# A change to a kernel

A Trainium2 kernel in raw Bass. Each change is traced through the code before it is run; then its result is given, and at the end why.

## The inputs

From the reference program:

~~~python
D_MODEL = 2048
BATCH = 1
SEQ = 512
DEPTH = 2
DEC_BATCH = 8
DEC_SEQ = 8
PAST_LEN = 2048
PAGE_SIZE = 128
D_A = D_MODEL // 2
HD_A = 64
N_Q_A = D_A // HD_A
N_KV_A = 4
GROUP_A = N_Q_A // N_KV_A
WINDOW = 128
D_B = D_MODEL // 2
DK_B = 128
DV_B = 128
H_B = D_B // DV_B
D_QKV_B = 2 * H_B * DK_B + H_B * DV_B
DN_CONV = 4
DN_CHUNK = 64
D_C = D_MODEL
CF_CONV = 31
N_EVEN = (DEPTH + 1) // 2
N_ODD = DEPTH // 2
D_IN_EVEN = N_Q_A * HD_A + 2 * N_KV_A * HD_A + D_A + D_QKV_B + 2 * H_B + D_B
D_IN_ODD = 3 * D_C
EPS = 1e-6
kernel_name = 'hybrid_swa_gdn_conformer_step'
_drawn_inputs = setup_inputs
def setup_inputs(seed: int = 0) -> dict:
    key = jax.random.key(seed)
    ks = jax.random.split(key, 24)
    f32 = jnp.float32
    def nrm(k, shape, scale):
        return jax.random.normal(k, shape, f32) * scale
    buf = min(WINDOW, PAST_LEN)
    dt = jnp.exp(jax.random.uniform(ks[12], (N_EVEN, H_B), f32, math.log(1e-3), math.log(1e-1)))
    return {
        'x_prompt': nrm(ks[0], (BATCH, SEQ, D_MODEL), 1.0),
        'x_sample': nrm(ks[1], (DEC_BATCH, DEC_SEQ, D_MODEL), 1.0),
        'cache_win_k': nrm(ks[2], (N_EVEN, DEC_BATCH, buf, N_KV_A, HD_A), 1.0),
        'cache_win_v': nrm(ks[3], (N_EVEN, DEC_BATCH, buf, N_KV_A, HD_A), 1.0),
        'state_dn': nrm(ks[4], (N_EVEN, DEC_BATCH, H_B, DK_B, DV_B), 0.1),
        'state_dn_conv': nrm(ks[5], (N_EVEN, DEC_BATCH, DN_CONV - 1, D_QKV_B), 1.0),
        'state_cf_conv': nrm(ks[6], (N_ODD, DEC_BATCH, CF_CONV - 1, D_C), 1.0),
        'norm_gain': 1.0 + nrm(ks[7], (DEPTH, D_MODEL), 0.02),
        'w_in_even': nrm(ks[8], (N_EVEN, D_MODEL, D_IN_EVEN), D_MODEL ** -0.5),
        'w_out_even': nrm(ks[9], (N_EVEN, D_A + D_B, D_MODEL), (D_A + D_B) ** -0.5),
        'attn_sinks': nrm(ks[10], (N_EVEN, N_Q_A), 0.5),
        'dn_conv_w': nrm(ks[11], (N_EVEN, DN_CONV, D_QKV_B), DN_CONV ** -0.5),
        'dn_a_log': jnp.log(jax.random.uniform(ks[13], (N_EVEN, H_B), f32, 1.0, 16.0)),
        'dn_dt_bias': dt + jnp.log(-jnp.expm1(-dt)),
        'dn_norm_gain': 1.0 + nrm(ks[14], (N_EVEN, DV_B), 0.02),
        'w_in_odd': nrm(ks[15], (N_ODD, D_MODEL, D_IN_ODD), D_MODEL ** -0.5),
        'w_out_odd': nrm(ks[16], (N_ODD, D_C, D_MODEL), D_C ** -0.5),
        'cf_conv_w': nrm(ks[17], (N_ODD, CF_CONV, D_C), CF_CONV ** -0.5),
        'cf_conv_b': nrm(ks[18], (N_ODD, D_C), 0.02),
        'cf_ln_gain': 1.0 + nrm(ks[19], (N_ODD, D_C), 0.02),
        'cf_ln_bias': nrm(ks[20], (N_ODD, D_C), 0.02),
        'final_norm_gain': 1.0 + nrm(ks[21], (D_MODEL,), 0.02),
    }
def setup_inputs(seed=0):
    import zlib
    import numpy as np
    out = dict(_drawn_inputs(seed))
    spreads = {}
    factors = {'attn_sinks': 32.622,
     'dn_norm_gain': 7.064,
     'cf_conv_b': 4.439,
     'cf_ln_gain': 31.198,
     'cf_ln_bias': 30.246,
     'final_norm_gain': 7.609}
    for name, (base, spread) in spreads.items():
        noise = np.random.default_rng([zlib.crc32(name.encode()), seed]).standard_normal(out[name].shape)
        drawn = base * np.exp(spread * noise) if base else spread * noise
        out[name] = jnp.asarray(drawn.astype(out[name].dtype))
    for name, factor in factors.items():
        out[name] = (out[name] * factor).astype(out[name].dtype)
    return out
~~~

## The kernel

This version passes the check below. Parts that the changes do not touch are left out, as marked.

~~~python
from contextlib import ExitStack
import numpy as np
import concourse.bass as bass
from concourse import mybir
F32 = mybir.dt.float32
F32R = mybir.dt.float32r
ALU = mybir.AluOpType
ACT = mybir.ActivationFunctionType
AX_X = mybir.AxisListType.X
P = 128
D = 2048
KT = D // P
# ... lines 13 to 15 left out
NS = NB * NT
HP, HS = SEQ // 2, NS // 2
HALF = HP + HS
TOK = 2 * HALF
H = 8
W = 128
EPS = 1e-6
# ... lines 23 to 28 left out
N_HEAD, N_KV, N_Q, N_ZA = 1, 1 + 4 * H, 5 + 4 * H, 13 + 4 * H
# ... lines 30 to 32 left out
N_OUT1 = N_Z1 + KT
N_TILES = N_OUT1 + KT
C_ID, C_TRI, C_ONE = 0, 128, 256
# ... lines 36 to 46 left out
P_G0, P_G1, P_GF = 0, 16, 32
# ... lines 48 to 55 left out
N_PARAM = P_SINKS + 1
# ... lines 57 to 59 left out
    def at(self, name, it=0):
# ... lines 61 to 122 left out
def by_slot(order, after):
    plan, last = {}, 0
    for n in order:
        last = max(last, _at[after[n]])
# ... lines 127 to 148 left out
NORM_START, NORM_VG, NORM_LN, NORM_END = 0, 1, 3, 4
SUMS_START, SUMS_VG, SUMS_MEAN, SUMS_LN, SUMS_END = 1, 2, 4, 5, 6
# ... lines 151 to 156 stand in the diff
    return (c // 2) * HALF + (c % 2) * P
def hybrid_step(nc, x, wt, w_ab, const, param, dn_prev, state_in, k_cache, v_cache, cf_prev,
                y, win_k, win_v, dn_out, dnc_out, cf_out, cfs_out, swk_out, swv_out, sdn_out):
    x1_dram = nc.dram_tensor("x1_scratch", (KT, P, TOK), F32, kind="Internal").ap()
    g_dram = nc.dram_tensor("gate_rows", (H, SEQ), F32, kind="Internal").ap()
    with ExitStack() as ctx:
        def sb(name, shape, dt=F32):
            return ctx.enter_context(nc.sbuf_tensor(name, shape, dt))
        def sem(name):
            return ctx.enter_context(nc.semaphore(name))
        act_hi = sb("act_hi", [P, KT, TOK], F32R)
        act_lo = sb("act_lo", [P, KT, TOK], F32R)
        full = sb("full", [P, KT, TOK])
# ... lines 170 to 173 left out
        par = sb("par", [P, N_PARAM])
        small = sb("small", [P, 464])
        arena = sb("arena", [P, 12076])
        acc = ctx.enter_context(nc.psum_tensor("acc", [P, 2, 2, 512], F32))
        gp = ctx.enter_context(nc.psum_tensor("gp", [P, 4, 512], F32))
        ident, tri, ones = cst[:, C_ID:C_ID + P], cst[:, C_TRI:C_TRI + P], cst[:, C_ONE:C_ONE + P]
# ... lines 180 to 186 left out
        def bank4(lo, n=1):
# ... lines 188 to 227 left out
        on = fa[:, 3584:4096].rearrange("p (c t) -> p c t", t=P)
# ... lines 229 to 263 left out
        w_used = sem("w_used")
        acc_free = [sem("acc_free0"), sem("acc_free1")]
        ahi_done, alo_even, alo_odd = sem("ahi_done"), sem("alo_even"), sem("alo_odd")
        scaled, sq_used = sem("scaled"), sem("sq_used")
        sq_done, sq_summed = sem("sq_done"), sem("sq_summed")
        ones_set = sem("ones_set")
        norm_sum, var_ready, root = sem("norm_sum"), sem("var_ready"), sem("root")
        half_done, half_added = sem("half_done"), sem("half_added")
        root_wide, root_out = sem("root_wide"), sem("root_out")
# ... lines 273 to 285 left out
        gated, halved = sem("gated"), sem("halved")
# ... lines 287 to 304 left out
        fin_stored = sem("fin_stored")
# ... lines 306 to 350 left out
        sqb = [arena[:, 0:TOK], arena[:, TOK:2 * TOK]]
        res = [arena[:, 2 * TOK:3 * TOK], arena[:, 3 * TOK:4 * TOK]]
        ssq, rstd = arena[:, 4 * TOK:5 * TOK], arena[:, 5 * TOK:6 * TOK]
        rstd_ps = mean_ps = gp[:, 0:2, 0:HALF]
# ... lines 355 to 359 left out
        prod = [arena[:, o + 8 * TOK + i * SEQ:o + 8 * TOK + (i + 1) * SEQ] for i in range(3)]
        pacc = arena[:, o + 8 * TOK + 3 * SEQ:o + 8 * TOK + 4 * SEQ]
        c_odd = arena[:, o + 8 * TOK + 4 * SEQ:o + 8 * TOK + 4 * SEQ + NS]
        tg = [arena[:, 3 * TOK:4 * TOK], arena[:, o + TOK:o + 2 * TOK]]
        csum = ssq
        ms6, r6, one_col = tiny(6), tiny(6), tiny(1)
# ... lines 366 to 371 stand in the diff
        assert ZRING * TOK <= 6 * TOK + 2 * SEQ
        def acc_of(s):
# ... lines 374 to 379 stand in the diff
            return ap.unsqueeze(1).to_broadcast([ap.shape[0], g, ap.shape[1]])
        @block.sync
        def _(sp):
            def weights(n):
                for half in range(2):
                    sp.wait_ge(wlo_done, 2 * (n - N_HEAD) + half - 1)
                    sp.dma_start(w_raw[:, half, :], wt[n - N_HEAD, :, half * 1024:(half + 1) * 1024]) \
                        .then_inc(raw_in[half], 16)
            def first_weights(half):
                sp.dma_start(w_raw[:, half, :], wt[0, :, half * 1024:(half + 1) * 1024]).then_inc(raw_in[half], 16)
            first_weights(0)
            sp.dma_start(par[:, P_G0:P_G0 + KT], param[:, P_G0:P_G0 + KT]).then_inc(gain_in, 16)
            for i in range(8):
                sp.dma_start(full[:, 2 * i:2 * i + 2, :], x[2 * i:2 * i + 2].rearrange("k p t -> p k t")) \
                    .then_inc(x_in[i], 16)
                if i == 1:
                    sp.dma_start(wab, w_ab.rearrange("p (k c) -> p k c", c=32)).then_inc(wab_in, 16)
                if i == 2:
                    first_weights(1)
                if i == 4:
                    sp.dma_start(par[:, P_G1:N_PARAM], param[:, P_G1:N_PARAM]).then_inc(par_in, 16)
            sp.dma_start(ident, const[:, C_ID:C_ID + P]).then_inc(ident_in, 16)
            weights(N_HEAD + 1)
            sp.dma_start(cst[:, C_TRI:N_CONST], const[:, C_TRI:N_CONST]).then_inc(cst_in, 16)
            sp.dma_start(dnc[:, :, 1:9, :], dn_prev).then_inc(prev_in, 16)
            for n in range(N_HEAD + 2, N_Q):
                weights(n)
            def sampled_state(h):
                if h == 0:
                    sp.wait_ge(dve_h.sem, dve_h.at("y", H - 1))
                    sp.wait_ge(state_out, 16 * H)
                    sp.wait_ge(dnc_stored, 16)
# ... lines 412 to 422 left out
            for s in sdn_stored:
                sp.wait_ge(s, 16 * (H // 4))
            sp.wait_ge(ys_done, 1)
            sp.dma_start(kc, k_cache.rearrange("r p b t -> p r b t")).then_inc(kc_in, 16)
            sp.dma_start(vc, v_cache.rearrange("p (b d) -> p b d", b=NB)).then_inc(vc_in, 16)
            for n in range(N_ZA + 1, N_OUT0):
                weights(n)
            def out_section(n0, source):
                weights(n0)
                weights(n0 + 1)
                if n0 == N_OUT0:
                    sp.wait_ge(gated, 1)
                    sp.wait_ge(out_small, 16 * n_small)
                    sp.wait_ge(vnew_stored, 32)
                else:
                    sp.wait_ge(acc_free[0], N_VG // 2 + 1 + KT)
                    sp.wait_ge(x1_stored, 16 * X1_STORES)
                for j in range(2):
                    sp.dma_start(res[j], source[j]).then_inc(res_in[j], 16)
                for i in range(0, KT // 2 - 1):
                    for j in range(2):
                        weights(2 * i + (n0 + 2 + j))
                        sp.wait_ge(acc_free[1 - j], i + ((n0 + j) // 2 + 1))
                        sp.dma_start(res[j], source[2 * i + 2 + j]).then_inc(res_in[j], 16)
            out_section(N_OUT0, x)
            for i in range(0, KT // 2):
                for b in range(2):
                    weights(4 * i + (N_VG + 2 * b))
                    weights(4 * i + (N_VG + 2 * b + 1))
                    sp.wait_ge(u_free[b], i + 1)
                    sp.dma_start(u_s[b][:, :, 0:CP], cf_prev[2 * i + b]).then_inc(uprev_in[b], 16)
            for n in range(N_Z1, N_OUT1):
                weights(n)
            out_section(N_OUT1, x1_dram)
# ... lines 457 to 463 stand in the diff
        def _(pe):
            def proj(m, s, e, frees_act=False):
# ... lines 466 to 468 left out
                if e == 0 and not (isinstance(m, int) and m == 0):
                    pe.wait_ge(acc_free[s], m)
                for k in (2 * e, 2 * e + 1):
                    wk = slice(k * P, (k + 1) * P)
# ... lines 473 to 476 left out
                if e % 4 == 3:
                    ins.then_inc(w_used, 1)
# ... lines 479 to 483 left out
            def first_tile(n, turn):
                m, s = n // 2, n % 2
                pe.wait_ge(wlo_done, 4 * m + 2 * s)
                pe.wait_ge(acc_free[s], m)
                order = split_order(turn)
                for step in range(KT + LOW_LAG[turn]):
                    for low, pos in ((False, step), (True, step - LOW_LAG[turn])):
# ... lines 491 to 493 left out
                        wk = slice(k * P, (k + 1) * P)
                        if low:
                            pe.wait_ge((alo_even, alo_odd)[k % 2], LO_BASE[turn] + pos // 2 + 1)
                        else:
                            pe.wait_ge(ahi_done, HI_BASE[turn] + pos + 1)
                        for j, (w, a) in enumerate([(w_hi, act_lo)] if low else [(w_hi, act_hi), (w_lo, act_hi)]):
                            for i in range(2):
                                ins = pe.matmul(acc[:, s, i, 0:HALF], w[:, s, wk], a[:, k, i * HALF:(i + 1) * HALF],
                                                start=(not low and pos == 0 and j == 0), stop=(low and pos == KT - 1))
                ins.then_inc(w_used, 2)
            def sum_channels(source):
                for i in range(2):
# ... lines 506 to 530 stand in the diff
                    if a == 0 and k % 8 == 0:
                        pe.wait_ge(wlo_done, 2 * (n - N_HEAD) + k // 8 + 1)
                    if a == 0 and k == 0:
# ... lines 534 to 540 stand in the diff
                    if a == 0 and k == KT - 1:
                        ins.then_inc(half_done, 1)
                    for at, step in between:
                        if at == k:
                            step()
            def half_part(turn, n, a, low, between=()):
                m, s = n // 2, n % 2
                for k in range(KT):
                    wk = slice(k * P, (k + 1) * P)
                    if low:
# ... lines 551 to 553 left out
                        if a == 1 and k % 8 == 7:
                            ins.then_inc(w_used, 1)
                    else:
                        if a == 0 and k % 8 == 0:
                            pe.wait_ge(wlo_done, 2 * (n - N_HEAD) + k // 8 + 1)
                        if a == 0 and k == 0 and m:
                            pe.wait_ge(acc_free[s], m)
# ... lines 561 to 579 left out
            def start_tile():
                lag = LOW_LAG[0]
                for step in range(KT + lag):
                    if step < KT:
                        k = step
                        wk = slice(k * P, (k + 1) * P)
# ... lines 586 to 595 left out
                    if k >= 0:
                        wk = slice(k * P, (k + 1) * P)
                        pe.wait_ge((alo_even, alo_odd)[k % 2], k // 2 + 1)
                        for i in range(2):
                            ins = pe.matmul(acc[:, 1, i, 0:HALF], w_hi[:, 1, wk], act_lo[:, k, token_half(i)],
                                            start=False, stop=(k == KT - 1))
                    if step < KT and step % 4 == 3:
                        gate_columns(step // 4)
                ins.then_inc(w_used, 2)
# ... lines 605 to 615 stand in the diff
                pe.wait_ge(ab_out, 1)
                pe.wait_ge(cst_in, 16)
                for c in range(NC):
# ... lines 619 to 636 left out
            def head_step(it, kb, name):
# ... lines 638 to 660 left out
                    pe.wait_ge(dve_h.sem, dve_h.at("X" if l == FIRST else f"X{l - 1}", it))
# ... lines 662 to 688 left out
                    pe.wait_ge(dve_h.sem, dve_h.at("on", it))
# ... lines 690 to 703 left out
                elif name[0] == "u":
                    c = int(name[1])
                    pe.wait_ge(dve_h.sem, dve_h.at(f"X{LEVELS - 1}" if c == 0 else f"r{c}", it))
# ... lines 707 to 709 left out
            def head_unit(hp, it=None, kb=0):
                for ti in range(4):
                    for e in range(8):
                        proj(2 * hp + (1 + ti) // 2, (1 + ti) % 2, e)
                        if 8 * ti + e == 0 and not (isinstance(it, int) and it == 0):
# ... lines 715 to 717 left out
            for ti in (2, 3):
                for e in range(8):
# ... lines 720 to 726 stand in the diff
                head_unit(2 * i + 2, 2 * i + 1, 1)
                head_unit(2 * i + 3, 2 * i + 2, 0)
            head_unit(8, 7, 1)
            def samp_step(name, g=None):
                pair = lambda g: slice(2 * g, 2 * g + 2)
                col = lambda g: slice(g * P, (g + 1) * P)
                head_rows = [slice(i * NS, (i + 1) * NS) for i in range(2)]
# ... lines 734 to 903 left out
            def out_section(n0, turn):
# ... lines 905 to 908 left out
                norm = NORM_VG if turn == 1 else NORM_END
# ... lines 910 to 933 left out
            channel_sums(ssq, True, False)
            pe.wait_ge(ln_sq, KT)
            channel_sums(sqb[1], False, True).then_inc(norm_sum, 1)
            tile_of((N_Z1 + 6) // 2, (N_Z1 + 6) % 2)
            spread_roots(NORM_LN)
            for i in range((N_Z1 + 7) // 2, N_OUT1 // 2):
                tile_of(i, 0)
                tile_of(i, 1)
# ... lines 942 to 955 stand in the diff
            def next_split(m, s, e):
                if e in (0, 4):
                    split_hi(m + s, 1 - s, e // 4)
            def tile_done(m, s):
                act.wait_ge(w_used, 4 * m + (2 * s + 2))
            def act_split(turn, first=0, last=KT):
                for k in split_order(turn)[first:last]:
# ... lines 963 to 965 left out
                    else:
                        act.wait_ge(gated, 2 if k == 7 else 1)
                    if e % 4 == 3:
                        act.wait_ge(w_used, 2 * (N_OUT0 if turn == 1 else N_OUT1) - 1 + half)
# ... lines 970 to 972 left out
            def half_split(turn, a, first, last):
                for k in range(first, last):
                    act.wait_ge(scaled, SCALED[turn] + KT * a + k + 1)
                    copy(act_hi[:, k, token_half(a)], full[:, k, token_half(a)]).then_inc(ahi_done, 1)
            def start_hi(k):
                act.wait_ge(x_in[k // 2], 16)
                copy(act_hi[:, k, :], full[:, k, :], par[:, P_G0 + k:P_G0 + k + 1]).then_inc(ahi_done, 1)
            def start_square(k):
# ... lines 981 to 986 stand in the diff
                start_hi(k)
                if k == 6:
# ... lines 989 to 997 stand in the diff
            copy(halves(ab_t[:, SEQ:TOK]), gp[:, 2:4, HP:HALF]).then_inc(ab_copied, 1)
            def head_act(it, kb, name):
                if name in ("ksq", "qsq"):
                    act.wait_ge(pe_h.sem, pe_h.at("kv_tok", it))
                    bank, lo = (0, 0) if name == "ksq" else (3, 4)
                    for c in range(NC):
                        ins = act.activation(kq_sq[:, lo + c, :], gp[:, bank, c * P:(c + 1) * P], ACT.Square,
                                             accum_out=kqsum[:, lo + c:lo + c + 1])
# ... lines 1006 to 1034 left out
            def z_gate(hp):
                act.wait_ge(acc_free[0], 2 * hp + 3)
# ... lines 1037 to 1049 left out
            for ti in range(1, 4):
                for e in range(8):
                    next_split((1 + ti) // 2, (1 + ti) % 2, e)
                    if ti == 2 and e == 4:
                        act.wait_ge(prep, 1)
                        act.activation(sp_e, xm, ACT.Exp).then_inc(act_t.sem, 1)
                        act.activation(tb, ab_tok[:, :, 8:16], ACT.Tanh, scale=0.5)
# ... lines 1057 to 1063 stand in the diff
                        act.activation(gates[:, :, KEK:KEL + 1, :], gates[:, :, KEK:KEL + 1, :], ACT.Exp) \
                           .then_inc(prep_act, 1)
                    if e == 6:
# ... lines 1067 to 1092 left out
            def att_exp(u):
                c = (u // 2) % 4
                lo = 0 if c else P
# ... lines 1096 to 1169 left out
            act.wait_ge(acc_free[1 - n % 2], (n - 1) // 2 + 1)
            act.activation(halves(za_t), acc_of(n % 2), ACT.Tanh, scale=0.5).then_inc(z_tanh, 1)
            def out_section(n0, turn):
                def post(j, jp, first=False):
                    if isinstance(j, int):
                        act.wait_ge(acc_free[(n0 + j) % 2], (n0 + j) // 2 + 1)
                    if not first:
                        act.wait_ge(sq_summed, SUM_BASE[turn] + j - 1)
                    act.activation(sqb[jp], full[:, j, :], ACT.Square).then_inc(sq_done, 1)
# ... lines 1179 to 1188 left out
                for i in range(0, KT // 2 - 2):
                    for b in range(2):
                        n = n0 + 3 + b
                        for half in range(2):
                            split_hi(i + (n + 1) // 2, (n + 1) % 2, half)
                        act.wait_ge(acc_free[1 - b], i + ((n0 + 2 + b) // 2 + 1))
                        post(2 * i + 2 + b, b)
                post_half(n0, turn, KT - 2, 0)
                post_half(n0, turn, KT - 1, 0)
            def post_half(n0, turn, j, a):
                if a == 0:
                    act.wait_ge(half_added, 2 * (turn // 2) + j - (KT - 3))
# ... lines 1201 to 1207 stand in the diff
            out_section(N_OUT0, 1)
            half_split(2, 0, 0, 4)
            post_half(N_OUT0, 1, KT - 2, 1)
            split_hi(N_VG // 2, N_VG % 2, 0)
            half_split(2, 0, 4, 8)
            split_hi(N_VG // 2, N_VG % 2, 1)
            half_split(2, 0, 8, 12)
            split_hi((N_VG + 1) // 2, (N_VG + 1) % 2, 0)
# ... lines 1216 to 1219 left out
            def gate(m, s, j, b, first=False):
                act.wait_ge(w_used, 4 * m + (2 * s + 2))
                if not first:
                    act.wait_ge(acc_free[0], j + N_VG // 2)
                act.activation(halves(tg[b]), acc_of(s), ACT.Sigmoid).then_inc(acc_free[1], 1)
            def taps(j, b, part):
                act.wait_ge(acc_free[0], j + (N_VG // 2 + 2))
# ... lines 1227 to 1260 left out
            def affine(k):
# ... lines 1262 to 1267 left out
                act.activation(sqb[k % 2], full[:, k, :], ACT.Tanh).then_inc(ln_tanh, 1)
            for t in range(KT + 1):
# ... lines 1270 to 1281 left out
                for k in LN_SQ.get(t, ()):
# ... lines 1283 to 1285 left out
                    act.activation(sqb[k % 2], full[:, k, :], ACT.Square).then_inc(ln_sq, 1)
# ... lines 1287 to 1295 left out
            out_section(N_OUT1, 3)
            post_half(N_OUT1, 3, KT - 2, 1)
# ... lines 1298 to 1304 stand in the diff
            def order(ins):
                dve_t.inc(ins)
            def fence():
                dve.wait_ge(dve_t.sem, dve_t.now())
            def tt(out, a, b, op):
                return dve.tensor_tensor(out, a, b, op)
            def stt(out, a, scalar, b, op0, op1):
                return dve.scalar_tensor_tensor(out=out, in0=a, scalar=scalar, in1=b, op0=op0, op1=op1)
            def ts(out, a, s0_, s1_=None, op0=ALU.mult, op1=None):
                if s1_ is None:
                    return dve.tensor_scalar(out, a, s0_, None, op0)
                return dve.tensor_scalar(out, a, s0_, s1_, op0, op1)
# ... lines 1317 to 1327 left out
            def token_norm(norm, sums):
                dve.wait_ge(norm_sum, sums)
                sums_ps = gp[:, 0, HALF:HALF + 6] if norm == NORM_START else gp[:, 3, 0:6]
                ts(ms6, sums_ps, 1.0 / D, EPS, MUL, ADD).then_inc(var_ready, 1)
                dve.wait_ge(root, norm + 1)
# ... lines 1333 to 1345 stand in the diff
                tt(act_lo[:, k, th], full[:, k, th], act_hi[:, k, th].bitcast(F32), SUB).then_inc(alo_even, 1)
            def start_lo(k):
                dve.wait_ge(ahi_done, k + 1)
                stt(act_lo[:, k, :], full[:, k, :], par[:, P_G0 + k:P_G0 + k + 1], act_hi[:, k, :].bitcast(F32), MUL,
# ... lines 1350 to 1362 left out
            tt(wab, wab, per_row(par[:, P_G0:P_G0 + KT], 32), MUL).then_inc(wab_scaled, 1)
# ... lines 1364 to 1382 left out
            def scaled_gates():
# ... lines 1384 to 1423 left out
            def gate_inputs():
# ... lines 1425 to 1434 left out
            def gate_scalars():
# ... lines 1436 to 1443 left out
            def gate_factors():
# ... lines 1445 to 1455 left out
            def gate_minus():
# ... lines 1457 to 1511 left out
            def head_dve(it, kb, name):
# ... lines 1513 to 1544 left out
                    dve.wait_ge(dve_h.sem, dve_h.at("mc", it))
# ... lines 1546 to 1557 left out
                elif name[0] == "X":
# ... lines 1559 to 1561 left out
                    if l < LEVELS - 1:
                        part = half_blocks(x_d.rearrange("p c t -> p (c t)"), l, 0)
                        ins = tt(part, part, half_blocks(gp[:, 2, 0:NC * HP2], l, 0), SUB)
                        if l not in IN_BLOCKS:
                            b_ = 1 << l
                            for h_ in diagonal:
                                part = xt[h_, :, h_][:, :, b_:2 * b_]
# ... lines 1569 to 1603 left out
                else:
                    pe_at("o_chan")
                    dve.wait_ge(z_put, it + 1)
                    dst = halves(full[:, 8 + it, :])[:, :, 0:HP]
                    ins = stt(dst, gp[:, 0, :].rearrange("p (a t) -> p a t", a=2), dng, dst, MUL, MUL)
                ins.then_inc(dve_h.sem, 1)
            def head_unit(hp, it=None, kb=0, convs=True):
                for ti in range(0 if hp else 1, 4):
                    for e in range(8):
# ... lines 1613 to 1627 left out
                                evacuate_kv(ti - 1)
                        if convs and ti and 2 <= e <= 5:
                            conv_tap(hp, 1 - kb, ti - 1, e - 2)
# ... lines 1631 to 1637 stand in the diff
                head_unit(2 * i + 2, 2 * i + 1, 1)
                head_unit(2 * i + 3, 2 * i + 2, 0)
            head_unit(8, 7, 1, convs=False)
            head_dve(H - 1, 1, "y")
            def samp_dve_step(name):
# ... lines 1643 to 1645 left out
                wide = lambda s_: by_pair(2)[:, :, s_ * NS:(s_ + 1) * NS]
# ... lines 1647 to 1708 left out
            def samp_out():
                dve.wait_ge(samp_pe, SPE["o_chan"])
                for a_ in range(2):
                    dst = full[:, 8:16, a_ * HALF + HP:(a_ + 1) * HALF]
# ... lines 1713 to 1715 left out
            def att_bias(u):
                r, c, jj = u // 8, (u // 2) % 4, u % 2
                lo = 0 if c else P
# ... lines 1719 to 1733 left out
            def att_probs(u):
                lo = 0 if (u // 2) % 4 else P
# ... lines 1736 to 1742 left out
            def za_product(i):
                n = N_ZA + i
                dve.wait_ge(z_tanh, H + i + 1)
                order(stt(halves(za_t), halves(za_t), 1.0, acc_of(n % 2), ADD, MUL))
                dve.wait_ge(attn_out, 8 * (i // 4 + 1))
                fence()
                dst = halves(full[:, i, :])[:, :, 0:HP]
                stt(dst, halves(za_t)[:, :, 0:HP], 0.5, dst, MUL, MUL)
                dve.tensor_copy(zs_samp[:, i], halves(za_t)[:, :, HP:HALF]).then_inc(acc_free[n % 2], 1)
# ... lines 1752 to 1784 left out
            def gate_samples(first, last):
                for a_ in range(2):
                    dst = full[:, first:last, a_ * HALF + HP:(a_ + 1) * HALF]
                    ins = stt(dst, zs_samp[:, first:last, a_, :], 0.5, dst, MUL, MUL)
                return ins
            own = lambda n_: dve.wait_ge(sa_dve, SAD[n_])
            for t in range(16):
                n = N_Q + t
                for e in range(8):
# ... lines 1794 to 1812 left out
                    if e == 4 and t > 8:
                        za_product(t - 9)
                        if t == 15:
                            own("out1")
                            for n_ in (N_ZA + 5, N_ZA + 6):
                                dve.wait_ge(acc_free[n_ % 2], n_ // 2 + 1)
                            gate_samples(0, 7).then_inc(gated, 1)
                    next_split(n // 2, n % 2, e)
            for pos in range(0, 11, 2):
# ... lines 1822 to 1830 stand in the diff
                    dve.wait_ge(res_in[jp], 16 * rnd + (16 if turn == 1 else 16 + 8 * KT))
                    tt(halves(full[:, j, :]), acc_of(s), halves(res[jp]), ADD).then_inc(acc_free[s], 1)
                for k in split_order(turn)[12 if turn == 1 else 10::2]:
                    act_lo_even(turn, k)
                for half in range(2):
                    split_lo((n0 + 1) // 2, (n0 + 1) % 2, half)
# ... lines 1837 to 1843 left out
                for i in range(0, KT // 2 - 2):
                    for b in range(2):
                        n = n0 + 3 + b
                        add_residual(i + (n - 1) // 2, (n - 1) % 2, 2 * i + 2 + b, b, i + 1)
                        for half in range(2):
                            split_lo(i + (n + 1) // 2, (n + 1) % 2, half)
# ... lines 1850 to 1862 stand in the diff
            half_roots(NORM_VG, 0)
            dve.wait_ge(x1_stored, 16 * KT)
            dve.wait_ge(root_out, NORM_VG + 1)
# ... lines 1866 to 1884 left out
            dve.wait_ge(root_out, NORM_VG + 2)
# ... lines 1886 to 1903 left out
            def conv_taps(j, b, rnd, taps):
                for k in taps:
                    wk = cfw[:, j, k:k + 1]
# ... lines 1907 to 2019 left out
        def _(pool):
# ... lines 2021 to 2024 left out
            def tt(out, a, b, op=ALU.mult):
                return pool.tensor_tensor(out, a, b, op)
# ... lines 2027 to 2031 left out
            def act_lo_odd(turn):
                for pos, k in list(enumerate(split_order(turn)))[1::2]:
                    pool.wait_ge(ahi_done, HI_BASE[turn] + pos + 1)
# ... lines 2035 to 2037 left out
            pool.memset(mhalf[:, 0:8], -0.5).then_inc(acc_free[0], 1)
            pool.memset(mhalf[:, 8:16], -0.5).then_inc(w_used, 2)
            order(pool.memset(eps_p2, EPS * P * P))
            def inverse_root(norm, cols=slice(0, 6)):
                pool.wait_ge(var_ready, norm + 1)
                tt(r6[:, cols], ms6[:, cols], mh[:, cols], ALU.pow).then_inc(root, 1)
            def half_lo_odd(turn, a, first, last):
                th = token_half(a)
                for k in range(first, last, 2):
# ... lines 2047 to 2053 stand in the diff
            fence()
            inverse_root(NORM_START)
            order(pool.memset(cin_p[:, 0:3], 0.0))
# ... lines 2057 to 2059 left out
            dnw = par[:, P_DNW:P_DNW + 12 * H].rearrange("p (h t) -> p h t", h=H)
# ... lines 2061 to 2069 left out
            def take_last(hp, j):
                m, s = 2 * hp + (1 + j) // 2, (1 + j) % 2
                pool.wait_ge(acc_free[s], m + 1)
# ... lines 2073 to 2075 left out
            def head_pool(it, name):
                own = lambda n: pool.wait_ge(pool_h.sem, pool_h.at(n, it))
                dv = lambda n: pool.wait_ge(dve_h.sem, dve_h.at(n, it))
# ... lines 2079 to 2097 left out
                    ins = tt(bp, bn, nrm[:, 0:4])
                elif name == "B":
                    dv("Mt")
# ... lines 2101 to 2107 stand in the diff
                    ins = tt(mtl[l % 2], mt, per_group(cst[:, lo:lo + P], 4))
                elif name == "f1":
                    own("qnrm")
# ... lines 2111 to 2232 left out
            pool.wait_ge(acc_free[(N_Q + 7) % 2], (N_Q + 7) // 2 + 1)
# ... lines 2234 to 2242 left out
            def out_section(turn):
                act_lo_odd(turn)
                base, summed = SQ_BASE[turn], SUM_BASE[turn]
                for j in range(2):
                    pool.wait_ge(sq_done, base + j + 1)
                    if j == 0:
                        pool.tensor_copy(ssq, sqb[0]).then_inc(sq_summed, 1)
                    else:
                        pool.wait_ge(sq_summed, summed + 1)
                        tt(ssq, ssq, sqb[1], ALU.add).then_inc(sq_summed, 1)
                for i in range(0, KT // 2 - 2):
                    for b in range(2):
                        pool.wait_ge(sq_done, 2 * i + (base + 3 + b))
                        pool.wait_ge(sq_summed, 2 * i + (summed + 2 + b))
                        tt(ssq, ssq, sqb[b], ALU.add).then_inc(sq_summed, 1)
# ... lines 2258 to 2262 left out
                inverse_root(NORM_VG if turn == 1 else NORM_END, slice(0, 3))
                if turn == 1:
                    half_lo_odd(2, 0, 1, 3)
# ... lines 2266 to 2272 stand in the diff
            out_section(1)
            def conv_tile(j, b, rnd):
                pool.wait_ge(acc_free[0], j + (N_VG // 2 + 2))
# ... lines 2276 to 2289 left out
            def sum_tile(j, source, ready):
                pool.wait_ge(ready, j + 1)
                if isinstance(j, int) and j == 0:
                    return pool.tensor_copy(csum, source).then_inc(c_summed, 1)
                pool.wait_ge(c_summed, j)
                tt(csum, csum, source, ALU.add).then_inc(c_summed, 1)
            conv_tile(0, 0, 0)
            conv_tile(1, 1, 0)
            pool.wait_ge(scaled, SCALED_END)
# ... lines 2299 to 2424 left out
~~~

## The check

Each version is built for the chip and then run in the instruction-level simulator with its race detector on. The run must end, and the outputs must be finite and agree with the reference within bounds. A version can fail by a data race, a semaphore race, a deadlock, NaN or inf, wrong values, a read of memory that it has not written, or a refusal by the build. The simulator fills memory that was never written with NaN and refuses most reads of bytes that still belong to an earlier tile.

## Change 1, to the kernel above

~~~diff
--- before.py
+++ after.py
@@ -151,6 +151,7 @@
 SCALED = (0, 0, 0)
 SCALED_END = 2 * KT
 X1_STORES = KT + 2
+LAST_SPLIT = 320
 def split_order(turn):
     return [*range(6), *range(8, KT), 6, 7] if turn == 1 else list(range(KT))
 def blk(c):
@@ -366,6 +367,8 @@
         r6_wide = arena[:, 4 * TOK:4 * TOK + 6 * P].rearrange("p (c t) -> p c t", t=P)
         NORM_CHUNKS = [a * HALF + o_ for a in range(2) for o_ in (0, P, HALF - P)]
         HALF_CHUNKS = (range(0, 3), range(3, 6))
+        LAST_NORM_CHUNKS = [0, P, LAST_SPLIT - P, LAST_SPLIT, TOK - P]
+        LAST_CHUNKS = (range(0, 3), range(3, 5))
         r6_half = [arena[:, i * TOK:i * TOK + 3 * P].rearrange("p (c t) -> p c t", t=P) for i in (5, 4)]
         HALF_ROOTS = [r6_half[0][:, c, :] for c in range(3)] + [r6_half[1][:, c, :] for c in range(3)]
         zring = [arena[:, o + (2 + i) * TOK:o + (3 + i) * TOK] for i in range(ZRING)]
@@ -374,6 +377,10 @@
             return acc[:, s, :, 0:HALF]
         def token_half(a):
             return slice(a * HALF, (a + 1) * HALF)
+        def part(a, last):
+            return (slice(0, LAST_SPLIT), slice(LAST_SPLIT, TOK))[a] if last else token_half(a)
+        def part_width(a, last):
+            return (LAST_SPLIT, TOK - LAST_SPLIT)[a] if last else HALF
         def per_row(ap, n):
             return ap.unsqueeze(2).to_broadcast([ap.shape[0], ap.shape[1], n])
         def per_group(ap, g):
@@ -457,7 +464,7 @@
             for a, first, step in ((0, 0, 1), (1, 1, 2)):
                 for k in range(first, KT, step):
                     sp.wait_ge(scaled, SCALED_END + KT * a + k + 1)
-                    sp.dma_start(y[k][:, token_half(a)], full[:, k, token_half(a)]).then_inc(fin_stored, 16)
+                    sp.dma_start(y[k][:, part(a, True)], full[:, k, part(a, True)]).then_inc(fin_stored, 16)
             for s, v in finals:
                 sp.wait_ge(s, v)
         @block.tensor
@@ -506,25 +513,29 @@
                     ins = pe.matmul(gp[:, i, 0:HALF], ones, source[:, i * HALF:(i + 1) * HALF],
                                     start=True, stop=True)
                 ins.then_inc(norm_sum, 1)
-            def channel_sums(source, start, stop, chunks=range(6), sums=gp[:, 3, :]):
+            def channel_sums(source, start, stop, chunks=range(6), sums=gp[:, 3, :], last=False):
                 for c in chunks:
-                    lo = NORM_CHUNKS[c]
+                    lo = (LAST_NORM_CHUNKS if last else NORM_CHUNKS)[c]
                     ins = pe.matmul(sums[:, c:c + 1], source[:, lo:lo + P], one_col, start=(start and c == chunks[0]),
                                     stop=(stop and c == chunks[-1]))
                 return ins
             def spread_roots(norm, chunks=range(6)):
                 pe.wait_ge(root_wide, norm + 1)
+                last = norm >= NORM_END
                 for c in chunks:
-                    lo = NORM_CHUNKS[c]
+                    a = int(c >= 3)
+                    lo = (LAST_NORM_CHUNKS if last else NORM_CHUNKS)[c] - part(a, last).start
                     wide = r6_wide[:, c, :] if len(chunks) == 6 else HALF_ROOTS[c]
-                    ins = pe.matmul(gp[:, lo // HALF, lo % HALF:lo % HALF + P], wide, ident,
+                    ins = pe.matmul(gp[:, a, lo:lo + P], wide, ident,
                                     start=True, stop=True)
                 ins.then_inc(root_out, 1)
             def half_sums(turn, a):
                 pe.wait_ge(sq_summed, SUM_BASE[turn] + KT - 1 + a)
-                channel_sums(ssq, True, False, HALF_CHUNKS[a])
+                last = turn == 3
+                chunks = (LAST_CHUNKS if last else HALF_CHUNKS)[a]
+                channel_sums(ssq, True, False, chunks, last=last)
                 pe.wait_ge(sq_done, SQ_BASE[turn] + KT + 2 * a)
-                channel_sums(sqb[1], False, True, HALF_CHUNKS[a]).then_inc(norm_sum, 1)
+                channel_sums(sqb[1], False, True, chunks, last=last).then_inc(norm_sum, 1)
             def half_tile(n, a, between=()):
                 m, s = n // 2, n % 2
                 for k in range(KT):
@@ -534,7 +545,8 @@
                         pe.wait_ge(acc_free[s], m)
                     wk = slice(k * P, (k + 1) * P)
                     for j, (w, x_) in enumerate(((w_hi, act_hi), (w_hi, act_lo), (w_lo, act_hi))):
-                        ins = pe.matmul(acc[:, s, a, 0:HALF], w[:, s, wk], x_[:, k, token_half(a)],
+                        ins = pe.matmul(acc[:, s, a, 0:part_width(a, n >= N_OUT1)], w[:, s, wk],
+                                        x_[:, k, part(a, n >= N_OUT1)],
                                         start=(k == 0 and j == 0), stop=(k == KT - 1 and j == 2))
                     if a == 1 and k % 8 == 7:
                         ins.then_inc(w_used, 1)
@@ -605,11 +617,11 @@
             start_tile()
             for e in range(8):
                 proj(1, 0, e)
-                if e == 3:
+                if e == 4:
                     pe.wait_ge(ones_set, 1)
                     pe.wait_ge(sq_used, KT)
                     channel_sums(ssq_start, True, True, range(6), gp[:, 0, HALF:]).then_inc(norm_sum, 1)
-                if e == 5:
+                if e == 6:
                     pe.wait_ge(ident_in, 16)
                     spread_roots(NORM_START)
             def gates_by_token():
@@ -720,7 +732,7 @@
                     proj((1 + ti) // 2, (1 + ti) % 2, e)
                     if (ti, e) == (2, 2):
                         gates_by_token()
-                    if (ti, e) == (2, 7):
+                    if (ti, e) == (3, 1):
                         gate_sums()
             head_unit(1, 0, 0)
             for i in range(0, 3):
@@ -942,14 +954,14 @@
             tile_of(N_OUT1 // 2, 0, frees_act=True)
             out_section(N_OUT1, 3)
             half_sums(3, 1)
-            spread_roots(NORM_END + 1, HALF_CHUNKS[1])
+            spread_roots(NORM_END + 1, LAST_CHUNKS[1])
         @block.scalar
         def _(act):
             def copy(out, in_, scale=1.0):
                 return act.activation(out, in_, ACT.Copy, scale=scale)
             def split_hi(m, s, half):
                 act.wait_ge(raw_in[half], 32 * m + 16 * s)
-                if not (isinstance(m, int) and m == 0):
+                if 2 * m + s > N_HEAD + 1:
                     act.wait_ge(w_used, 4 * m + (2 * s - 3 + half))
                 hs_ = slice(half * 1024, (half + 1) * 1024)
                 copy(w_hi[:, s, hs_], w_raw[:, half, :]).then_inc(whi_done, 1)
@@ -981,6 +993,7 @@
                 if k >= 8:
                     act.wait_ge(sq_used, k - 7)
                 act.activation(sq_start[k % 8], full[:, k, :], ACT.Square).then_inc(sq_done, 1)
+            act.wait_ge(w_used, 2)
             split_hi(0, 1, 0)
             act.wait_ge(gain_in, 16)
             for k in range(KT):
@@ -989,9 +1002,10 @@
                     split_hi(0, 1, 1)
                 if k > 6:
                     start_square(k - 7)
-                if k in (13, 15):
-                    split_hi(1, 0, (k - 13) // 2)
-            for k in range(KT - 7, KT):
+            split_hi(1, 0, 0)
+            start_square(KT - 7)
+            split_hi(1, 0, 1)
+            for k in range(KT - 6, KT):
                 start_square(k)
             act.wait_ge(gate_cols, 1)
             copy(halves(ab_t[:, 0:SEQ]), gp[:, 2:4, 0:HP])
@@ -1057,7 +1071,7 @@
                         act.activation(ea, par[:, P_ALOG:P_ALOG + 8], ACT.Exp)
                         act.wait_ge(act_t.sem, 1)
                         act.activation(sp_e, sp_e, ACT.Ln, bias=1.0).then_inc(prep_act, 1)
-                    if ti == 3 and e == 2:
+                    if ti == 3 and e == 3:
                         act.wait_ge(prep, 3)
                         act.activation(egl_s, egl_s, ACT.Exp)
                         act.activation(gates[:, :, KEG, :], gates[:, :, KEG, :], ACT.Exp)
@@ -1201,7 +1215,7 @@
                     act.wait_ge(sq_summed, SUM_BASE[turn] + j - 1)
                 else:
                     act.wait_ge(acc_free[(n0 + j) % 2], (n0 + j) // 2 + 1)
-                th = token_half(a)
+                th = part(a, turn == 3)
                 act.activation(sqb[j % 2][:, th], full[:, j, th], ACT.Square).then_inc(sq_done, 1)
                 if turn == 1:
                     act.dma_start(x1_dram[j][:, th], full[:, j, th]).then_inc(x1_stored, 16)
@@ -1298,7 +1312,7 @@
             post_half(N_OUT1, 3, KT - 1, 1)
             for k in range(0, KT, 2):
                 act.wait_ge(scaled, SCALED_END + KT + k + 1)
-                act.dma_start(y[k][:, token_half(1)], full[:, k, token_half(1)]).then_inc(fin_stored, 16)
+                act.dma_start(y[k][:, part(1, True)], full[:, k, part(1, True)]).then_inc(fin_stored, 16)
             act.wait_ge(fin_stored, 32 * KT)
         @block.vector
         def _(dve):
@@ -1333,13 +1347,16 @@
                 dve.tensor_copy(r6_wide, per_row(r6, P)).then_inc(root_wide, 1)
             def half_variance(norm, sums, a):
                 dve.wait_ge(norm_sum, sums)
-                ts(ms6[:, 3 * a:3 * a + 3], gp[:, 3, 3 * a:3 * a + 3], 1.0 / D, EPS, MUL, ADD).then_inc(var_ready, 1)
+                n_ = len(LAST_CHUNKS[a]) if norm >= NORM_END else 3
+                ts(ms6[:, 3 * a:3 * a + n_], gp[:, 3, 3 * a:3 * a + n_], 1.0 / D, EPS, MUL, ADD).then_inc(var_ready, 1)
             def half_roots(norm, a):
                 dve.wait_ge(root, norm + 1)
-                dve.tensor_copy(r6_half[a], per_row(r6[:, 3 * a:3 * a + 3], P)).then_inc(root_wide, 1)
+                n_ = len(LAST_CHUNKS[a]) if norm >= NORM_END else 3
+                dve.tensor_copy(r6_half[a][:, 0:n_, :], per_row(r6[:, 3 * a:3 * a + n_], P)).then_inc(root_wide, 1)
             def half_scale(gain, a, k):
-                dst = full[:, k, token_half(a)]
-                stt(dst, dst, par[:, gain + k:gain + k + 1], rstd_ps[:, a, :], MUL, MUL).then_inc(scaled, 1)
+                last = gain == P_GF
+                dst = full[:, k, part(a, last)]
+                stt(dst, dst, par[:, gain + k:gain + k + 1], gp[:, a, 0:part_width(a, last)], MUL, MUL).then_inc(scaled, 1)
             def half_lo_even(turn, a, k):
                 th = token_half(a)
                 dve.wait_ge(ahi_done, HI_BASE[turn] + KT * a + k + 1)
@@ -1631,7 +1648,7 @@
                         if convs and ti and e == 7:
                             silu(hp, 1 - kb, ti - 1)
                         next_split(2 * hp + (1 + ti) // 2, (1 + ti) % 2, e)
-            GATE_STEPS = {(1, 1): scaled_gates, (2, 3): gate_inputs, (2, 6): gate_scalars, (3, 0): gate_factors, (3, 3): gate_minus}
+            GATE_STEPS = {(1, 1): scaled_gates, (2, 3): gate_inputs, (2, 6): gate_scalars, (3, 1): gate_factors, (3, 5): gate_minus}
             head_unit(0, kb=1)
             head_unit(1, 0, 0)
             for i in range(0, 3):
@@ -1822,9 +1839,10 @@
                 act_lo_even(1, split_order(1)[pos])
                 if pos == 4:
                     za_scale(7)
-            za_product(7)
-            dve.wait_ge(acc_free[(N_ZA + 7) % 2], (N_ZA + 7) // 2 + 1)
-            gate_samples(7, 8).then_inc(gated, 1)
+                if pos == 6:
+                    za_product(7)
+                    dve.wait_ge(acc_free[(N_ZA + 7) % 2], (N_ZA + 7) // 2 + 1)
+                    gate_samples(7, 8).then_inc(gated, 1)
             def out_section(n0, turn):
                 def add_residual(m, s, j, jp, rnd):
                     dve.wait_ge(w_used, 4 * m + (2 * s + 2))
@@ -1850,13 +1868,13 @@
                 add_half(n0, turn, KT - 2, 0)
                 add_half(n0, turn, KT - 1, 0)
             def add_half(n0, turn, j, a):
-                n, th = n0 + j, token_half(a)
+                n, th = n0 + j, part(a, turn == 3)
                 if a == 0:
                     dve.wait_ge(half_done, 2 * (turn // 2) + j - (KT - 3))
                     dve.wait_ge(res_in[j % 2], 8 * KT * (1 + turn // 2))
                 else:
                     dve.wait_ge(w_used, 2 * n + 2)
-                tt(full[:, j, th], acc[:, n % 2, a, 0:HALF], res[j % 2][:, th], ADD) \
+                tt(full[:, j, th], acc[:, n % 2, a, 0:part_width(a, turn == 3)], res[j % 2][:, th], ADD) \
                     .then_inc(half_added if a == 0 else acc_free[n % 2], 1)
             out_section(N_OUT0, 1)
             half_variance(NORM_VG, SUMS_VG, 0)
@@ -2047,7 +2065,7 @@
                     pool.wait_ge(ahi_done, HI_BASE[turn] + KT * a + k + 1)
                     tt(act_lo[:, k, th], full[:, k, th], act_hi[:, k, th].bitcast(F32), ALU.subtract).then_inc(alo_odd, 1)
             def sum_half(turn, a):
-                th = token_half(a)
+                th = part(a, turn == 3)
                 pool.wait_ge(sq_done, SQ_BASE[turn] + KT - 1 + 2 * a)
                 pool.wait_ge(sq_summed, SUM_BASE[turn] + KT - 2 + a)
                 tt(ssq[:, th], ssq[:, th], sqb[0][:, th], ALU.add).then_inc(sq_summed, 1)
@@ -2101,7 +2119,7 @@
                     ins = tt(mtl[0], mt, per_group(cst[:, C_BLK:C_BLK + P], 4))
                 elif name[0] == "L":
                     l = int(name[1])
-                    dv("Mt" if l == 3 else "mc")
+                    dv("Mt" if l == 3 else "X")
                     if l >= FIRST + 2:
                         pool.wait_ge(pe_h.sem, pe_h.at(f"a{l - 2}", it))
                     lo = C_LVL + (l - FIRST) * P
@@ -2266,7 +2284,7 @@
                 sum_half(turn, 1)
                 if turn == 1:
                     half_lo_odd(2, 0, 3, 11)
-                inverse_root(NORM_VG + 1 if turn == 1 else NORM_END + 1, slice(3, 6))
+                inverse_root(NORM_VG + 1 if turn == 1 else NORM_END + 1, slice(3, 6 if turn == 1 else 5))
                 if turn == 1:
                     half_lo_odd(2, 0, 11, KT)
                     half_lo_odd(2, 1, 1, KT)
~~~

### Trace

1. Hunks, roughly in the diff's order.
 - `LAST_SPLIT = 320`, `LAST_NORM_CHUNKS`, `LAST_CHUNKS`, `part`, `part_width`: a second way to split the 576 tokens.
 - SP store of `y`, and ACT store of part 1 of the even rows: `part(a, True)` and `part(1, True)` on `full` and `y`.
 - PE `channel_sums`, `spread_roots`, `half_sums`, `half_tile`: `acc` banks, `gp` banks 0, 1 and 3.
 - PE start: sums move from e 3 to 4, roots from 5 to 6; `gate_sums` moves from (2, 7) to (3, 1).
 - Last `spread_roots` takes `LAST_CHUNKS[1]`.
 - ACT `split_hi`: its `w_used` wait is skipped for tile 2; a new `act.wait_ge(w_used, 2)` stands first. Tile 2's splits move behind the `start_hi` loop. One exp moves to (3, 3). `post_half` uses `part`.
 - DVE `half_variance`, `half_roots`, `half_scale`, `add_half`: new widths. `GATE_STEPS` moves two steps. `za_product(7)` moves to pos 6.
 - Pool `sum_half`: new range; "L" steps wait for "X" instead of "mc"; last `inverse_root` takes columns 3 to 4.

2. Geometry. SEQ 512 and NS 64 give HALF 288, TOK 576. `part(0, True)` is 0:320 and `part(1, True)` is 320:576, width 256. `LAST_NORM_CHUNKS` is [0, 128, 192, 320, 448]. Chunks 0 to 2 end at 128, 256, 320; chunks 3 and 4 end at 448 and 576. Every token is covered and no chunk crosses 320.

3. Does the wider matmul fit its bank? `acc[:, s, a, 0:part_width(...)]` is 320 fp32, or 1280 bytes, in a bank of 512 fp32. The PSUM page's limit of one bank holds. `n >= N_OUT1` is false for N_OUT0 + 14 and true for N_OUT1 + 14 and + 15, and `add_half` picks by `turn == 3`, which is the same tiles. Writer and reader agree at 0:320 and 0:256.

4. Square and sum of the last turn. `post_half` writes `sqb[j % 2][:, th]` and `sum_half` adds `ssq[:, th]`, both with `part(a, turn == 3)`. For a = 0 the matmuls of chunks 0 to 2 read only 0:320 of `ssq` and `sqb[1]`, exactly what is finished then. For a = 1, chunks 3 and 4 read 320:576. With the old 288 boundary left in any one of these, columns 288 to 319 would be stale; all the printed places changed together.

5. `has_written` bits in gp bank 3. `channel_sums(ssq, True, False, range(3, 5))` starts at c = 3, clears the bank's bits, then c = 4 overwrites on clear bits. The `sqb[1]` call has start False and adds to columns 3 and 4. Columns 0 to 2 are complete by then and are not added to again. `chunks[-1]` is 4 and gets stop.

6. Roots. `inverse_root(..., slice(3, 5))`, `ms6[:, 3:5]` and `r6[:, 3:5]` match n_ = 2, since norm is NORM_END + 1 = 5. `r6_half[1][:, 0:2, :]` is what `HALF_ROOTS[3]` and `[4]` name. Column 5 is neither written nor read. `spread_roots` writes for c = 0, 1, 2 gp bank 0 at 0, 128, 192, reaching 320; for c = 3, 4, lo − 320 is 0 and 128 in bank 1. `half_scale` reads `gp[:, a, 0:320]` or `0:256`. Chunks 1 and 2 overlap in 192:256 with equal values and start True on each. For earlier norms, `NORM_CHUNKS` less 0 or 288 gives 0, 128, 160 twice, the old addresses.

7. Stores and the in-place scale. Scaling part 0 of row k touches 0:320 while ACT squares 320:576 of rows 14 and 15: disjoint. The SP loop stores part 0 of all k and part 1 of odd k, ACT part 1 of even k. 16 + 8 + 8 is 32 stores, which meets `32 * KT` = 512 for `fin_stored`.

8. Does the name `part` clash? `part = half_blocks(...)` stands inside `head_dve` and `part` is a parameter of `taps`; both are local. `half_scale` and `add_half` see the new function.

9. `split_hi` for tile 2 no longer waits. Tile 2 has m = 1, s = 0, so 2 > 2 is false. The dropped waits were `w_used` 1 and 2, and Pool's `memset(mhalf[:, 8:16]...).then_inc(w_used, 2)` met them. There is no tile 0, so nothing reads `w_hi` slot 0 before. The new first wait for 2 can be met only by that memset, since PE's increments need `whi_done` from ACT after it. Tile 3 still waits for 3 + half. No race and no cycle.

10. ACT order at the start. Squares run 0 to 8 in the loop, then 9, then 10 to 15: all sixteen. Square 8 waits `sq_used` 1, now ahead of tile 2's first split. `raw_in` 32 needs SP's weights(2), behind `wlo_done` 1 and 2 of tile 1, whose high halves ACT issued first. The producer of `sq_used` is in unprinted lines.

11. PE sums at e = 4. `proj(1, 0, 4)` now runs before `channel_sums`, so tile 2's second half must be split without waiting for the norm. On ACT `split_hi(1, 0, 1)` precedes squares 10 to 15, so `sq_used` 16 cannot come sooner anyway. On DVE the low half must stand ahead of `token_norm(NORM_START, ...)`, which waits `norm_sum`. Lines 1364 to 1382 are left out, so this place stays open. The roots at e = 6 lie after the copies and change no bank.

12. Gates. PE `gate_sums` at (3, 1) follows projections of tile 4, whose halves are split at ti = 2. DVE `gate_factors` at (3, 1) may wait on it; ACT's exp at (3, 3) waits `prep` 3; DVE `gate_minus` is at (3, 5). ACT's split of tile 5's first half is at (3, 0), ahead of the exp, and the second at (3, 4), behind it. The chain PE (3, 1), DVE (3, 1), ACT (3, 3), DVE (3, 5) runs one way.

13. `za_product(7)` at pos 6. `split_order(1)[6]` is 8. `za_scale(7)` at pos 4 stays ahead, and `za_product(6)` ran at t = 15, so ACT's `z_tanh` can be issued. ACT needs `gated` 2 only for k = 7, at pos 13. DVE's later low splits are not needed by tile N_ZA + 7, so nothing circular appears; `gate_samples(7, 8)` still follows the `acc_free` wait.

14. Pool "L". The step "X" exists: PE waits `dve_h.at("X" if l == FIRST ...)`. L4 overwrites `mtl[0]`, which "B" filled, and no `pe_h` wait may cover it at FIRST + 1. If "X" follows "mc", as the printed order of the DVE branches suggests, the wait is stronger than before. X needs nothing from L4 in the printed lines; the slot table is left out.

15. Weighing. The new split agrees at every printed writer and reader, the dropped wait is covered, and the moved gate steps stay ordered. What remains is a possible hang at step 11 or 14, resting on unseen lines. The riskiest new access is `half_scale`'s read of `gp[:, 0, 0:320]`, closed by `ins = pe.matmul(gp[:, a, lo:lo + P], wide, ident,` with lo = 192. The forecast is a pass.

Verdict before the run: it passes the check (chance of passing: 84 in 100).

### Result

The version passed the check. It also gave the right result on a Trainium2 chip.

## Why change 1 passed

A near version failed with a semaphore race:

~~~text
SemaphoreRace: PE (I-948) increments semaphore 128:w_used from 2 to 4 and is not ordered after Activation (I-16110)'s wait for it >= 1, which can be met by Pool (I-23460) (incremented it to 2) and also by this update: on hardware the wait may pass after either.
~~~

From that version to this one:

~~~diff
--- before.py
+++ after.py
@@ -962,5 +962,5 @@
             def split_hi(m, s, half):
                 act.wait_ge(raw_in[half], 32 * m + 16 * s)
-                if not (isinstance(m, int) and m == 0):
+                if 2 * m + s > N_HEAD + 1:
                     act.wait_ge(w_used, 4 * m + (2 * s - 3 + half))
                 hs_ = slice(half * 1024, (half + 1) * 1024)
@@ -994,4 +994,5 @@
                     act.wait_ge(sq_used, k - 7)
                 act.activation(sq_start[k % 8], full[:, k, :], ACT.Square).then_inc(sq_done, 1)
+            act.wait_ge(w_used, 2)
             split_hi(0, 1, 0)
             act.wait_ge(gain_in, 16)
~~~

The easiest place to break is `w_used` at the start. Pool raises it to 2 in one increment, `.then_inc(w_used, 2)`, and PE's `start_tile` adds 2 more. Under the old condition tile 2's first split waits for 4 + (0 − 3 + 0) = 1. The change puts that split behind the `start_hi` loop. By then ACT has supplied every high part for tile 1, so nothing makes PE's increment wait for ACT's wait.

The message says so: PE's update "from 2 to 4" is "not ordered after" Activation's wait for >= 1, which Pool also meets. The rule, taken from the message, is that a wait which either of two increments can meet is refused unless the later increment is ordered after it or after the increment that the wait counted.

Here `if 2 * m + s > N_HEAD + 1:` drops tile 2's waits, and `act.wait_ge(w_used, 2)` stands before `split_hi(0, 1, 0)`. PE's increment needs operands that ACT makes afterwards, so only Pool can meet that wait.

In the kernel before the change the wait for 1 came at k = 13, ahead of `start_hi(14)` and `start_hi(15)`, which held PE's increment behind it; the wait for 2 was then already met by Pool's increment.

The trace in hindsight. Step 9 decided it: the early wait "can be met only by that memset". It did not spell out the race that the old wait would have had after the move. Step 13 is false in "only for k = 7, at pos 13": `split_order(1)` has 6 + 8 entries before its closing 6, 7, so k = 7 is at pos 15 and pos 13 holds k = 15. Step 11 (low split against the norm) and step 14 (order of "mc" and "X", cover for `mtl[0]`) rested on left-out lines. The pass settles both doubts for the simulator, and the correct chip run shows no hang there. Step 11's "lie after the copies" was a guess. Step 1 is false in "One exp moves to (3, 3)": the block under `if ti == 3 and e == 3:` holds three `ACT.Exp` activations, on `egl_s`, on `gates` at `KEG` and on `gates` at `KEK:KEL + 1`, and all three move.

To carry over. When a semaphore wait moves later on its engine, check whether another engine's later increment can now also meet it, as PE's could once the split stood behind the last `start_hi`.
